# A change to a kernel

A Trainium2 kernel in Tile. Each change is traced through the code before it is run; then its result is given, and at the end why.

## The inputs

From the reference program:

~~~python
D_MODEL = 1024
BATCH = 1
SEQ = 512
DEPTH = 2
HEAD_DIM = 64
ROT_DIM = HEAD_DIM // 4
ROPE_THETA = 500000.0
BLOCK_Q = 128
NORM_EPS = 1e-6
D_FF = 2816
DIL_PAIRS = ((128, 1), (512, 4), (2048, 16))
A_GROUPS = len(DIL_PAIRS)
A_SLOTS = 6
B_HEADS = 8
B_KV = 2
B_REP = B_HEADS // B_KV
CMP_BLOCK = 32
CMP_STRIDE = 16
CMP_HIDDEN = 2 * HEAD_DIM
SEL_BLOCK = 64
N_SELECT = 16
WINDOW = 512
FORCE_SCORE = 1e4
C_HEADS = 6
A_WIDTH = A_SLOTS * HEAD_DIM
B_WIDTH = B_HEADS * HEAD_DIM
C_WIDTH = C_HEADS * HEAD_DIM
MIX_WIDTH = A_WIDTH + B_WIDTH + C_WIDTH
A_IN = 3 * A_GROUPS * A_WIDTH
B_Q_IN = B_WIDTH
B_KV_IN = 3 * 2 * B_KV * HEAD_DIM
B_GATE_IN = 3 * B_HEADS
B_IN = B_Q_IN + B_KV_IN + B_GATE_IN
C_IN = 3 * C_WIDTH
IN_WIDTH = A_IN + B_IN + C_IN
kernel_name = 'hybrid_dilated_nsa_stickbreak_macaron'
_drawn_inputs = setup_inputs
def setup_inputs(seed: int = 0) -> dict:
    key = jax.random.key(seed)
    ks = jax.random.split(key, 24)
    def nrm(k, shape, fan_in):
        return jax.random.normal(k, shape, jnp.float32) * (fan_in ** -0.5)
    def gain(k, shape):
        return 1.0 + 0.01 * jax.random.normal(k, shape, jnp.float32)
    L = DEPTH
    x = jax.random.normal(ks[0], (BATCH, SEQ, D_MODEL), jnp.float32)
    offset = jax.random.randint(ks[1], (BATCH, 1), 0, 1024)
    positions = (offset + jnp.arange(SEQ, dtype=jnp.int32)[None, :]).astype(jnp.int32)
    return {
        'x': x,
        'positions': positions,
        'norm_ffn1': gain(ks[2], (L, D_MODEL)),
        'ffn1_w1': nrm(ks[3], (L, D_MODEL, D_FF), D_MODEL),
        'ffn1_w3': nrm(ks[4], (L, D_MODEL, D_FF), D_MODEL),
        'ffn1_w2': nrm(ks[5], (L, D_FF, D_MODEL), D_FF),
        'norm_mix': gain(ks[6], (L, D_MODEL)),
        'w_in': nrm(ks[7], (L, D_MODEL, IN_WIDTH), D_MODEL),
        'cmp_pe_k': 0.1 * jax.random.normal(ks[8], (L, CMP_BLOCK, HEAD_DIM), jnp.float32),
        'cmp_w1_k': nrm(ks[9], (L, CMP_BLOCK * HEAD_DIM, CMP_HIDDEN), CMP_BLOCK * HEAD_DIM),
        'cmp_w2_k': nrm(ks[10], (L, CMP_HIDDEN, HEAD_DIM), CMP_HIDDEN),
        'cmp_pe_v': 0.1 * jax.random.normal(ks[11], (L, CMP_BLOCK, HEAD_DIM), jnp.float32),
        'cmp_w1_v': nrm(ks[12], (L, CMP_BLOCK * HEAD_DIM, CMP_HIDDEN), CMP_BLOCK * HEAD_DIM),
        'cmp_w2_v': nrm(ks[13], (L, CMP_HIDDEN, HEAD_DIM), CMP_HIDDEN),
        'w_gate': nrm(ks[14], (L, D_MODEL, 3 * D_MODEL), D_MODEL),
        'w_up': nrm(ks[15], (L, MIX_WIDTH, D_MODEL), B_WIDTH),
        'w_out': nrm(ks[16], (L, D_MODEL, D_MODEL), D_MODEL),
        'norm_ffn2': gain(ks[17], (L, D_MODEL)),
        'ffn2_w1': nrm(ks[18], (L, D_MODEL, D_FF), D_MODEL),
        'ffn2_w3': nrm(ks[19], (L, D_MODEL, D_FF), D_MODEL),
        'ffn2_w2': nrm(ks[20], (L, D_FF, D_MODEL), D_FF),
        'norm_final': gain(ks[21], (D_MODEL,)),
    }
def setup_inputs(seed=0):
    import zlib
    import numpy as np
    out = dict(_drawn_inputs(seed))
    spreads = {}
    factors = {'norm_ffn1': 8.0,
     'norm_mix': 8.0,
     'cmp_pe_k': 8.0,
     'cmp_pe_v': 14.064,
     'norm_ffn2': 8.0,
     'norm_final': 30.101}
    for name, (base, spread) in spreads.items():
        noise = np.random.default_rng([zlib.crc32(name.encode()), seed]).standard_normal(out[name].shape)
        drawn = base * np.exp(spread * noise) if base else spread * noise
        out[name] = jnp.asarray(drawn.astype(out[name].dtype))
    for name, factor in factors.items():
        out[name] = (out[name] * factor).astype(out[name].dtype)
    return out
~~~

## The kernel

This version passes the check below. Parts that the changes do not touch are left out, as marked.

~~~python
from collections import deque
from contextlib import ExitStack
import concourse.bass as bass
import concourse.tile as tile
from concourse import mybir
from concourse._compat import with_exitstack
F32 = mybir.dt.float32
F32R = mybir.dt.float32r
I32 = mybir.dt.int32
AF = mybir.ActivationFunctionType
ALU = mybir.AluOpType
AX = mybir.AxisListType
S = 512
# ... lines 14 to 20 stand in the diff
EPS = 1e-6
NEG = -1.0e30
INV_FREQ = (1.0, 0.1939227432012558, 0.03760603070259094, 0.007292664609849453, 0.0014142135623842478,
            0.00027424818836152554, 5.3182957344688475e-05, 1.0313385246263351e-05)
MAGIC = 12582912.0
CHUNK = 1024
def _split(v, bits, parts):
    import math
    out = []
    for _ in range(parts - 1):
        if v == 0.0:
            out.append(0.0)
            continue
        e = math.floor(math.log2(abs(v)))
        q = 2.0 ** (e - bits + 1)
        p = math.trunc(v / q) * q
        out.append(p)
        v -= p
    out.append(v)
    return out
class Unit:
    def __init__(self, make, need=None, gap=0.0, tiles=0, pt=False):
        self.make, self.need, self.gap, self.tiles, self.pt = make, need, gap, tiles, pt
        self.t_fin = self.p_fin = not pt
        self.due, self.kind = 0.0, ""
class Trunk:
    def __init__(self, ctx, tc, ins, out):
        self.ctx, self.tc, self.nc, self.ins, self.out = ctx, tc, tc.nc, ins, out
        self.done, self.over, self.obs = set(), set(), {}
# ... lines 50 to 56 left out
        self.wp = pool("wp", bufs=2)
        self.dp = pool("dp", bufs=2, space=bass.MemoryType.DRAM)
        self.acc_p = pool("acc", bufs=4, space=PS)
        self.s_p = pool("sps", bufs=1, space=PS)
        self.t_p = pool("tps", bufs=2, space=PS)
        self.o_p = pool("ops", bufs=1, space=PS)
    def mm(self, out, lhsT, rhs, start, stop, **kw):
        n = 1
        for d in rhs.shape[1:]:
            n *= d
        if rhs.dtype == F32R and n >= 256:
            self.clock += n / 2.4
        else:
            self.clock += max(200.0, 4 * n / 2.4)
        self.nc.tensor.matmul(out, lhsT, rhs, start=start, stop=stop, **kw)
    def acc(self):
        return self.acc_p.tile([128, 512], F32, tag="acc", name="acc")
    def sps(self):
        return self.s_p.tile([128, 512], F32, tag="s", name="sps")
    def tps(self):
        return self.t_p.tile([128, 512], F32, tag="t", name="tps")
    def ops(self):
        return self.o_p.tile([128, 512], F32, tag="o", name="ops")
# ... lines 80 to 95 left out
    def load_x(self, gi):
# ... lines 97 to 100 left out
        for i, nm in enumerate(("norm_ffn1", "norm_mix", "norm_ffn2")):
# ... lines 102 to 113 left out
        self.G = self.ctile([128, 120], F32, "G")
        ps = self.tps()
        self.transpose(ps[:, :120], gr[:120, :])
        nc.vector.tensor_copy(self.G, ps[:, :120])
        self.h, self.gh, self.gl, self.normed = [], [], [], gi
        pss = []
        for k in range(KD):
            ps = (self.acc, self.acc, self.acc, self.acc, self.tps, self.tps, self.sps, self.ops)[k]()
# ... lines 122 to 138 left out
    def after_traced(self):
        st = ExitStack()
        for e in (mybir.EngineType.DVE, mybir.EngineType.Pool, mybir.EngineType.Activation):
            last = next((i for i in reversed(self.nc.cur_bb.bb.instructions) if i.engine == e), None)
            if last is not None:
                st.enter_context(self.tc.issue_after(last))
        return st
    def mix_constants(self):
        nc = self.nc
        ct = self.ctile
        with self.tc.tile_pool(name="cw", bufs=1) as cw:
            def W(name, shape=(128, 64)):
# ... lines 151 to 184 left out
            for m, step in ((a1, 4096.0), (a2, 4096.0 * 1024.0)):
# ... lines 186 to 190 left out
                p3 = _split(phi, 12, 3)
# ... lines 192 to 243 left out
    def stat_add(self, k, h, square=None, stream=False, pin=False):
        nc = self.nc
        first = k == 0
        if first:
            self.ss = self.rp.tile([128, 512], F32, tag="ss", name="ss", bufs=1)
        t = self.ss if first else self.rp.tile([128, 512], F32, tag="hr", name="sq", bufs=2)
        if square:
            i = nc.scalar.activation(t, h, AF.Square)
            if pin:
                self.tc.keep_in_program_order(i)
        else:
            nc.gpsimd.tensor_tensor(t, h, h, op=ALU.mult)
        if not first:
            (nc.vector if stream else nc.gpsimd).tensor_tensor(self.ss, self.ss, t, op=ALU.add)
    def rstd(self, dil=False):
        nc = self.nc
        ps = self.tps()
# ... lines 261 to 266 left out
        ms, r, t, rq = tile_("ms"), tile_("r"), tile_("rt"), tile_("rq")
# ... lines 268 to 270 left out
        nc.vector.tensor_tensor(t, ms, r, op=ALU.mult)
# ... lines 272 to 277 left out
    def rbcast(self):
        nc = self.nc
        ps = self.tps()
# ... lines 281 to 283 left out
        self.Rb = self.rp.tile([128, 512], F32, tag="Rb", name="Rb", bufs=1)
        nc.scalar.activation(self.Rb, ps, AF.Copy)
    def scaled(self, k, src, gi, pin=False):
        nc = self.nc
        g = self.G[:, gi * 8 + k:gi * 8 + k + 1]
        hi = self.gp.tile([128, 512], F32R, tag="gh", name="gh")
        lo = self.gp.tile([128, 512], F32R, tag="gl", name="gl")
        i = nc.scalar.activation(hi, src, AF.Copy, scale=g)
        if pin:
            self.tc.keep_in_program_order(i)
        nc.vector.scalar_tensor_tensor(lo, src, g, hi.bitcast(F32), op0=ALU.mult, op1=ALU.subtract)
        self.gh.append(hi)
        self.gl.append(lo)
    def norm(self, gi):
        if self.normed == gi:
            return
        self.normed, self.gh, self.gl = gi, [], []
        for k in range(KD):
            self.scaled(k, self.h[k], gi)
    def wsplit(self, srcs, nk, n):
        nc = self.nc
        m = nk * n
        raw = self.wp.tile([128, CHUNK], F32, tag="raw", name="raw", bufs=3)
        v = raw[:, :m].rearrange("p (k c) -> p k c", k=nk)
        for c0, cn, src in srcs:
            nc.sync.dma_start(v[:, :, c0:c0 + cn], src.rearrange("(k p) c -> p k c", p=128))
        his, los = [], []
        kk = CHUNK // 2 // n
        for k in range(0, nk, kk):
            x = v[:, k:min(k + kk, nk)]
            hi, lo = self.wtiles(x.shape[1], n)
            nc.scalar.activation(hi, x, AF.Copy)
            nc.vector.tensor_tensor(lo, x, hi.bitcast(F32), op=ALU.subtract)
# ... lines 317 to 319 left out
    def wtiles(self, k, n):
        return [self.wp.tile([128, CHUNK // 2], F32R, tag=t, name=t, bufs=4)[:, :k * n]
                .rearrange("p (k c) -> p k c", k=k) for t in ("whi", "wlo")]
    def wload(self, src, nk, n):
        raw = self.wp.tile([128, CHUNK], F32, tag="raw", name="raw", bufs=3)
        v = raw[:, :nk * n].rearrange("p (k c) -> p k c", k=nk)
        self.nc.sync.dma_start(v, src.rearrange("(k p) c -> p k c", p=128))
        return v
    def start_stream(self, *queues):
        self.queues = [[iter(q), None] for q in queues]
        self.nsplit = 0
        self.job = self.cur = self.run = self.rest = None
        self.fetch()
    def fetch(self):
        self.cur = None
        e = self.job and next(self.job, None)
        if not e:
            self.job = None
            for q in self.queues:
                if q[1] is None:
                    q[1] = next(q[0], None)
                if q[1] and (q[1][0] is None or q[1][0]()):
# ... lines 342 to 347 left out
    def later(self, n=99):
        while n and self.rest:
            if next(self.rest, 1):
                self.rest = None
            n -= 1
    def step(self):
        if self.run is None:
            if self.cur is None:
                self.fetch()
                if self.cur is None:
                    return False
            use, w, n = self.cur
            self.fetch()
            self.later(n)
            self.run = use(*w)
# ... lines 363 to 365 left out
    def until(self, cond):
        while not cond():
            if not self.step():
                raise RuntimeError("the stream of weights is stuck")
    def weave(self, units):
# ... lines 371 to 378 left out
        def resume(u):
            r = next(u.gen, None)
            if r is None:
                act.remove(u)
            else:
                u.kind, u.due = r[0], self.clock + r[1]
        while pend or act:
            u = next((u for i, u in enumerate(act) if u.due <= self.clock and may(i)), None)
            if u is not None:
                resume(u)
                continue
            p = pend[0] if pend and len(act) < 7 and (pend[0].need is None or pend[0].need()) and (
                sum(a.tiles for a in act) + pend[0].tiles <= 6) else None
            if p is not None and self.clock >= launch:
                pend.popleft()
                p.gen = p.make(p)
                act.append(p)
                launch = self.clock + p.gap
                resume(p)
                continue
            if self.step():
                continue
            times = [u.due for i, u in enumerate(act) if may(i)] + ([launch] if p is not None else [])
# ... lines 402 to 408 stand in the diff
            for ci, kn in enumerate(kcuts):
                def use(hi, lo, k0=k0, kn=kn, ci=ci):
# ... lines 411 to 417 stand in the diff
                            cs = slice(j * 128, (j + 1) * 128)
                            for k in range(kj, min(kj + 2, kn)):
                                g = k0 + k
                                self.mm(p, hi[k][:, cs], xh[g], start=(g == 0), stop=False)
                                self.mm(p, hi[k][:, cs], xl[g], start=False, stop=False)
                                self.mm(p, lo[k][:, cs], xh[g], start=False, stop=(g == nk - 1))
                                if each and g == nk - 1:
                                    each(j, p)
                                if k < kn - 1 or j == 0:
                                    yield 0
                    if ci < len(after) and after[ci]:
                        after[ci]()
                    if post and k0 + kn == nk:
                        post(ps)
                    yield 1
# ... lines 433 to 454 stand in the diff
            st["fp"] = st["cm"].__enter__()
        def finished():
# ... lines 457 to 747 stand in the diff
        n = sum(w for _, w in cols)
        ps = []
        tok = (lambda t, j: t.rearrange("p (m c) -> p c m", c=4)[:, j, :]) if dil else (
            lambda t, j: t[:, j * 128:(j + 1) * 128])
        def entries():
            for ci, k0 in enumerate(range(0, KD, kn)):
                srcs, o = [], 0
                for c, w in cols:
                    srcs.append((o, w, W[k0 * 128:(k0 + kn) * 128, c:c + w]))
                    o += w
                def use(hi, lo, k0=k0, ci=ci):
                    if k0 == 0:
                        if pre:
                            pre()
                        ps.extend(self.acc() for _ in range(4))
                    for j in range(4):
                        p = ps[j][:, :n]
                        for k in range(kn):
                            g = k0 + k
                            xh, xl = tok(self.gh[g], j), tok(self.gl[g], j)
                            self.mm(p, xh, hi[k], start=(g == 0), stop=False)
                            self.mm(p, xl, hi[k], start=False, stop=False)
                            self.mm(p, xh, lo[k], start=False, stop=(g == KD - 1))
                            if k < kn - 1:
                                yield 0
                        if k0 + kn == KD:
                            evac(j, ps[j])
                        if j < 3:
                            yield 0
                    if ci < len(after) and after[ci]:
                        after[ci]()
                    if k0 + kn == KD and post:
                        post()
                    yield 1
                yield srcs, kn, n, use
        return ready, entries()
    def rope(self, x, dil, H):
        nc = self.nc
        c0 = 4 if dil else 0
        shp = [128, 4, H, 16]
        cos = self.cos[:, c0:c0 + 4, None, :].to_broadcast(shp)
        sin = self.sin[:, c0:c0 + 4, None, :].to_broadcast(shp)
        ta, tb = self.et("ra"), self.et("rb")
        a = ta[:, :64 * H].rearrange("p (t h d) -> p t h d", t=4, h=H)
        b = tb[:, :64 * H].rearrange("p (t h d) -> p t h d", t=4, h=H)
# ... lines 793 to 795 left out
        nc.gpsimd.tensor_tensor(x[:, :, :, 0:8], a[:, :, :, 0:8], b[:, :, :, 8:16], op=ALU.subtract)
        nc.gpsimd.tensor_tensor(x[:, :, :, 8:16], a[:, :, :, 8:16], b[:, :, :, 0:8], op=ALU.add)
    def st(self, dt, name):
        return self.mp.tile([128, 512], dt, tag="st", name=name, bufs=12)
    def trans4(self, view):
        ps = self.tps()
# ... lines 802 to 804 left out
    def q_stacks(self, view):
        nc = self.nc
        ps = self.trans4(view)
        out = []
        for h in range(2):
            t = self.st(F32R, "qs")
            own = slice(64 * h, 64 * h + 64)
            oth = slice(64 - 64 * h, 128 - 64 * h)
            nc.scalar.activation(t[own], ps[own], AF.Copy)
            nc.vector.tensor_tensor(t[oth], ps[own], t[own].bitcast(F32), op=ALU.subtract)
            out.append(t)
        return out
    def k_dup(self, view):
        nc = self.nc
        ps = self.trans4(view)
        hi, lo = self.st(F32R, "kh"), self.st(F32R, "kl")
        nc.scalar.activation(hi, ps, AF.Copy)
        nc.vector.tensor_tensor(lo, ps, hi.bitcast(F32), op=ALU.subtract)
        return hi, lo
    def scores(self, ps, q, k, i, n):
        self.mm(ps, q[:, i * 128:(i + 1) * 128], k[0][:, :n], start=True, stop=False)
        self.mm(ps, q[:, i * 128:(i + 1) * 128], k[1][:, :n], start=False, stop=True)
    def v_split(self, V2, j, ps, heads, r):
        nc = self.nc
        src = ps.rearrange("p (h d) -> p h d", d=64)
        hi, lo = V2[:, j, :heads, 0:64], V2[:, j, :heads, 64:128]
        nc.scalar.activation(hi, src, AF.Copy, scale=r)
        nc.vector.scalar_tensor_tensor(lo, src, r, hi.bitcast(F32), op0=ALU.mult, op1=ALU.subtract)
    def attend(self, U, u, q, k, chain, V2, h, O, new, first, last, end):
        nc = self.nc
        es = []
        if u == 0:
            ps, e = self.sps(), self.et("e")
# ... lines 838 to 842 left out
        else:
            for i in (2, 3):
                n = 128 * (i + 1)
                ps, e = self.sps(), self.et("e")
# ... lines 847 to 854 left out
        for b in range(0, len(blocks), 2):
            T = self.tps()
# ... lines 857 to 864 left out
            else:
                c0 = 0
# ... lines 867 to 873 left out
        U.t_fin = True
# ... lines 875 to 886 left out
        U.p_fin = True
# ... lines 888 to 895 left out
        hi = self.mp.tile([128, 512], F32R, tag="oh", name="oh", bufs=5)
        lo = self.mp.tile([128, 512], F32R, tag="ol", name="ol", bufs=5)
        nc.scalar.activation(hi, src, AF.Copy)
        nc.vector.tensor_tensor(lo, src, hi.bitcast(F32), op=ALU.subtract)
        return hi, lo
    def c_inputs(self, l, p):
        nc = self.nc
        c = self.cin[p] = {}
        def pre():
# ... lines 905 to 909 left out
        def evac(j, ps):
            r, rq = self.r[:, j:j + 1], self.rq[:, j:j + 1]
            nc.scalar.activation(c["nq"][:, j, :], ps[:, 0:128], AF.Copy, scale=rq)
            nc.scalar.activation(
                c["nk"][:, j, :].rearrange("p (h r d) -> p h r d", h=2, r=2),
                ps[:, 128:256].rearrange("p (h d) -> p h d", h=2)[:, :, None, :].to_broadcast([128, 2, 2, 64]),
                AF.Copy, scale=r)
            self.v_split(c["v"], j, ps[:, 256:384], 2, r)
        return self.project_in(l, [(C_IN0 + t * 384 + p * 128, 128) for t in range(3)], 2, False, evac, pre,
                               lambda: self.done.add(("c", l, p)),
                               after=(None, None, lambda: self.rstd(True), self.rbcast) if p == 0 else ())
# ... lines 921 to 933 left out
    def c_unit(self, l, p, h, u):
# ... lines 935 to 945 left out
        def make(U):
            c = self.cin[p]
            def first(O):
# ... lines 949 to 951 left out
            def end(O):
                if u == 1:
                    if h == 0:
                        c["of"] = self.mp.tile([128, 512], F32, tag="of", name="of", bufs=1)
                    self.head_out(O["t"], h, c["of"])
                    O["free"] = self.clock + 2500
                    if h == 1:
                        self.oc.append(self.o_split(c["of"]))
                        self.done.add(("co", l, p))
                        if p == 2:
                            self.done.add(("cdone", l))
# ... lines 963 to 967 left out
    def gate(self, l, mx, mq, out, ready=None, keep=None):
        nc = self.nc
        def post(ps):
            for j, p in enumerate(ps):
                t = out(j)
                nc.vector.tensor_tensor(t, p, self.Rb, op=ALU.mult)
                nc.scalar.activation(t, t, AF.Tanh, scale=0.5)
                if keep:
                    keep(j, t)
        return self.proj(self.ins["w_gate"][l], 0, (4, 4), mx * D + mq * 256, lambda: (self.gh, self.gl), post,
                         ready=ready)
    def up(self, l, r0, mq, o, post, ready=None, load=None):
# ... lines 980 to 987 left out
        for mq in range(4):
            yield self.gate(l, 2, mq, lambda j, mq=mq: out(j, mq),
                            lambda mq=mq: (("mixing", l) if mq < 4 else ("co", l, 1) if mq < 2 else ("cmp", l)) in self.done)
    def up_first(self, l, o, ready):
        nc = self.nc
        for mq in range(4):
            def post(ps, mq=mq):
                for j in range(2):
                    y = self.y[2 * mq + j]
                    nc.vector.scalar_tensor_tensor(y, y, 1.0, ps[j], op0=ALU.add, op1=ALU.mult)
# ... lines 998 to 1002 left out
        for mq in range(n):
# ... lines 1004 to 1008 left out
    def merge(self, l, mx, r0, o, ready):
        nc = self.nc
        for mq in range(4):
# ... lines 1012 to 1015 left out
            def load(mq=mq, ts=ts):
                for j in range(2):
                    nc.sync.dma_start(out(j, ts), self.gates[mx, mq][:, j, :])
            def post(ps, mq=mq, ts=ts):
                for j in range(2):
                    y = self.y[2 * mq + j]
                    nc.vector.scalar_tensor_tensor(ts[j], ts[j], 1.0, ps[j], op0=ALU.add, op1=ALU.mult)
                    (nc.gpsimd if mx else nc.vector).tensor_tensor(y, y, ts[j], op=ALU.add)
                if mq == 3:
                    self.done.add(("merge", l, mx))
# ... lines 1026 to 1030 left out
    def project_out(self, l):
        nc = self.nc
        yh, yl, h = [], [], []
        def pre():
            for k in range(KD):
                hi = self.gp.tile([128, 512], F32R, tag="gh", name="yh")
                lo = self.gp.tile([128, 512], F32R, tag="gl", name="yl")
# ... lines 1038 to 1041 left out
        for mq in range(4):
            def post(ps, mq=mq):
                for j in range(2):
                    m = 2 * mq + j
                    t = self.rp.tile([128, 512], F32, tag="hr", name="hr", bufs=2)
                    nc.sync.dma_start(t, self.spill[:, m, :])
                    hn = self.hp.tile([128, 512], F32, tag="h", name="h")
                    nc.vector.scalar_tensor_tensor(hn, ps[j], 0.5, t, op0=ALU.mult, op1=ALU.add)
                    h.append(hn)
                    self.stat_add(m, hn)
                if mq == 3:
                    self.h = h
                    self.done.add(("out", l))
            yield self.proj(self.ins["w_out"][l], 0, (4, 4), mq * 256, lambda: (yh, yl), post,
                            pre=pre if mq == 0 else None,
                            ready=lambda: ("merge", l, 0) in self.done and ("merge", l, 1) in self.done)
    def b_inputs(self, l):
# ... lines 1059 to 1062 left out
        def evac_q(j, ps):
            for p in range(4):
                nc.scalar.activation(b["q"][p][:, j, :], ps[:, p * 128:(p + 1) * 128], AF.Copy,
                                     scale=self.rq[:, j:j + 1])
        yield self.project_in(l, [(B_IN0, 512)], 2, False, evac_q, pre_q)
        b["v"], b["k"], b["nk"] = [], [None, None], []
        for br in range(2):
            def pre(br=br):
                if br == 0:
                    b["v"] = [self.mp.tile([128, 4, 2, 128], F32R, tag="v2", name="vb", bufs=3) for _ in range(2)]
                    b["natc"] = self.mp.tile([128, 4, 256], F32, tag="nat", name="natc", bufs=2)
                    b["gl"] = self.mp.tile([128, 4, 24], F32, tag="gl", name="glog", bufs=1)
                b["nk"].append(self.mp.tile([128, 4, 2, 2, 64], F32, tag="nat", name="natk", bufs=2))
            def evac(j, ps, br=br):
                r = self.r[:, j:j + 1]
                if br == 0:
                    nc.scalar.activation(b["natc"][:, j, :], ps[:, 0:256], AF.Copy, scale=r)
                    ps = ps[:, 256:512]
                else:
                    nc.vector.tensor_scalar(b["gl"][:, j, :], ps[:, 256:280], r, None, op0=ALU.mult)
                nc.scalar.activation(b["nk"][br][:, j], ps[:, 0:128].rearrange("p (g d) -> p g d", g=2)[:, :, None, :]
                                     .to_broadcast([128, 2, 2, 64]), AF.Copy, scale=r)
                self.v_split(b["v"][br], j, ps[:, 128:256], 2, r)
            def post(br=br):
                if br == 1:
                    glf = b["gl"].rearrange("p t n -> p (t n)")
                    nc.scalar.activation(glf, glf, AF.Tanh, scale=0.5)
                    nc.vector.tensor_scalar(glf, glf, 0.5, 0.5, op0=ALU.mult, op1=ALU.add)
                    b["g"] = b["gl"].rearrange("p t (h b) -> p t h b", b=3)
                self.done.add(("b", l, br))
            need = (("bk", l, 0),) if br else (("cp", l, 2), ("co", l, 1))
            ready = lambda need=need: all(f in self.done for f in need)
# ... lines 1095 to 1116 left out
    def b_compress(self, l):
        nc, ins = self.nc, self.ins
        def make(U):
            b, mp = self.b, self.mp
            hid = []
            for kv in range(2):
# ... lines 1123 to 1125 left out
                for g in range(2):
# ... lines 1127 to 1130 left out
                    src = x2.rearrange("p (c t) -> p t c", t=16)
# ... lines 1132 to 1134 left out
                w1 = ins[("cmp_w1_k", "cmp_w1_v")[kv]][l]
# ... lines 1136 to 1152 left out
                hd = mp.tile([128, 2, 31], F32, tag=f"hid{kv}", name="hid", bufs=1)
# ... lines 1154 to 1156 left out
            w2 = mp.tile([128, 3, 64], F32, tag="cw2", name="cw2", bufs=1)
# ... lines 1158 to 1231 left out
    def b_unit(self, l, h, br, u):
        nc = self.nc
        pair, hh, g = h // 2, h % 2, h // 4
# ... lines 1235 to 1255 left out
            def end(O):
                if h == 3 and br == 0 and u == 1:
                    self.done.add(("cqfree", l))
                if br == 1 and u == 1:
                    if hh == 0:
                        b["of"] = self.mp.tile([128, 512], F32, tag="of", name="of", bufs=1)
                    self.head_out(O["t"], hh, b["of"])
                    O["free"] = self.clock + 2500
                    if hh == 1:
                        self.ob.append(self.o_split(b["of"]))
                        if h == 7:
                            self.done.add(("bdone", l))
# ... lines 1268 to 1281 left out
            def evac(j, ps, g=g, dil=dil):
                r = self.r[:, 4 * dil + j:4 * dil + j + 1]
                nc.scalar.activation(a["nat"][g][:, j, :], ps[:, 0:256], AF.Copy, scale=r)
                nc.vector.tensor_scalar(a["v"][g][:, j, :], ps[:, 256:384], r, None, op0=ALU.mult)
            def post(g=g, dil=dil):
                self.rope(a["nat"][g].rearrange("p t (h d) -> p t h d", d=64), dil, 4)
                self.done.add(("a", l, p, g))
# ... lines 1289 to 1324 left out
    def a_unit(self, l, p):
        nc = self.nc
        def make(U):
# ... lines 1328 to 1407 left out
            O = self.ops()
# ... lines 1409 to 1449 left out
        src = O.rearrange("p (c m) -> p m c", c=4)
        hv, lv = (t.rearrange("p (m c) -> p m c", c=4) for t in (hi, lo))
        nc.scalar.activation(hv, src, AF.Copy)
        nc.vector.tensor_tensor(lv, src, hv.bitcast(F32), op=ALU.subtract)
# ... lines 1454 to 1515 left out
        self.gb = [self.gp.tile([128, 512], F32, tag="gl", name="gb") for _ in range(2)]
        self.o = [[self.gp.tile([128, 512], F32, tag="gh", name="o") for _ in range(2)] for _ in range(4)]
        self.sm = self.gp.tile([128, 512], F32, tag="gl", name="so")
# ... lines 1519 to 1525 left out
    def part_out(self, mq):
        nc = self.nc
        cs = slice((mq % 2) * 256, (mq % 2) * 256 + 256)
        pss = [self.tps(), self.tps() if mq < 3 else self.sps()]
        for jj in range(2):
            for k in range(2):
                for j in (2 * jj, 2 * jj + 1):
                    c = (j % 2) * 256 + k * 128
                    self.transpose(pss[jj][:, c:c + 128], self.h[2 * mq + k][:, j * 128:(j + 1) * 128])
        for j in range(4):
            sq = self.gp.tile([128, 512], F32, tag="gl", name="sq")[:, 0:256]
            v = pss[j // 2][:, (j % 2) * 256:(j % 2) * 256 + 256]
            nc.scalar.activation(sq, v, AF.Square, accum_out=self.so[:, j, mq:mq + 1])
            if mq < 3:
                nc.vector.tensor_tensor(self.o[j][mq // 2][:, cs], v, self.gb[mq // 2][:, cs], op=ALU.mult)
        return pss
    def finish(self):
        nc = self.nc
        ms, r, t = (self.sm[:, 16 + 4 * i:20 + 4 * i] for i in range(3))
        nc.scalar.activation(t, self.so[:, :, 0], AF.Sqrt)
        pss = self.part_out(3)
        nc.vector.tensor_reduce(ms, self.so, axis=AX.X, op=ALU.add)
# ... lines 1548 to 1550 left out
        nc.vector.tensor_tensor(t, ms, r, op=ALU.mult)
# ... lines 1552 to 1583 left out
        t.start_stream(jobs(), (j for l in range(depth) for j in t.side_jobs(l)))
# ... lines 1585 to 1596 left out
def kernel(**inputs):
# ... lines 1598 to 1603 left out
    for name in _INS:
        a = _np.ascontiguousarray(_np.asarray(inputs[name]))
        arrays[f"in_{name}_dram"] = a
        ins[name] = nc.dram_tensor(f"in_{name}_dram", a.shape, mybir.dt.from_np(a.dtype), kind="ExternalInput").ap()
# ... lines 1608 to 1612 left out
~~~

## The check

Each version is built for the chip and then run in the instruction-level simulator with its race detector on. The run must end, and the outputs must be finite and agree with the reference within bounds. A version can fail by a data race, a semaphore race, a deadlock, NaN or inf, wrong values, a read of memory that it has not written, or a refusal by the build. The simulator fills memory that was never written with NaN and refuses most reads of bytes that still belong to an earlier tile. Tile gives a tile its slot at its first write; tiles of one tag take their slots in the order in which the code first writes them, while other ready work may be reordered; a deadlock over slots is found when the kernel is built.

## Change 1, to the kernel above

~~~diff
--- before.py
+++ after.py
@@ -14,7 +14,6 @@
 D = 1024
 KD = D // 128
 DFF = 2816
-THIRDS = ((0, 6), (6, 8), (14, 8))
 A_IN = 3456
 B_IN0 = A_IN
 C_IN0 = A_IN + 512 + 768 + 24
@@ -402,7 +401,7 @@
             if not times:
                 raise RuntimeError("the units are stuck")
             self.clock = max(self.clock, min(times))
-    def proj(self, W, r0, kcuts, c0, xs, post, pre=None, ready=None, after=(), each=None):
+    def proj(self, W, r0, kcuts, c0, xs, post, pre=None, ready=None, after=(), each=None, banks=None):
         ps, nk = [], sum(kcuts)
         def entries():
             k0 = 0
@@ -411,7 +410,7 @@
                     if k0 == 0:
                         if pre:
                             pre()
-                        ps.extend((self.acc(), self.acc()))
+                        ps.extend(b() for b in banks or (self.acc, self.acc))
                     xh, xl = xs()
                     for kj in range(0, kn, 2):
                         for j, p in enumerate(ps):
@@ -433,22 +432,12 @@
                 yield [(0, 256, W[r0 + k0 * 128:r0 + (k0 + kn) * 128, c0:c0 + 256])], kn, 256, use
                 k0 += kn
         return ready, entries()
-    PRODUCTS = ((0, 0, 0, 0), (4, 4, 0, 1), (1, 1, 1, 0), (6, 2, 1, 1), (3, 3, 2, 0), (5, 5, 2, 1), (2, 6, 3, 0))
-    def act(self, *a, **k):
-        self.nc.scalar.activation(*a, **k)
-    def dve(self, f, *a, **k):
-        getattr(self.nc.vector, f)(*a, **k)
-    def pool(self, f, *a, **k):
-        getattr(self.nc.gpsimd, f)(*a, **k)
     def ffn(self, l, w1, w3, w2, gi, nxt=None):
         nc = self.nc
         w1, w3, w2 = (self.ins[n][l] for n in (w1, w3, w2))
         G = lambda: (self.gh, self.gl)
-        st = {"x": [], "pull": []}
-        seg = THIRDS
-        last_f = seg[-1][0] + seg[-1][1] - 2
-        def pull():
-            st["pull"].pop(0)()
+        st = {"hi": [], "lo": []}
+        banks3 = ((self.tps, self.tps), (self.sps, self.ops))
         def begin():
             self.norm(gi)
             st["cm"] = self.tc.tile_pool(name=f"ffn{gi}", bufs=1)
@@ -457,291 +446,91 @@
             st["cm"].__exit__(None, None, None)
             self.done.add(("ffn", gi))
             self.over.add(("ffn", nxt))
-        def x_pair(p):
-            fp = st["fp"]
-            hi, lo = (fp.tile([128, 4, 256], F32R, tag=f"{t}{p}", name=t, bufs=1) for t in ("xh", "xl"))
-            w = fp.tile([128, 4, 256], F32, tag="w", name="hg", bufs=1)
-            T = fp.tile([128, 4, 256], F32, tag="T", name="T", bufs=1)
-            for j in range(2):
-                k = 2 * p + j
-                self.act(w[:, 2 * j:2 * j + 2].rearrange("p n c -> p (n c)"), self.h[k], AF.Copy,
-                         scale=self.G[:, gi * 8 + k:gi * 8 + k + 1])
-            self.differences(T, w.rearrange("p (a n) c -> p a n c", a=2), self.dve if 1 else self.pool)
-            self.act(hi, T, AF.Copy)
-            self.dve("tensor_tensor", lo, T, hi.bitcast(F32), op=ALU.subtract)
-            st["x"].append(tuple([g[2 * p][:, :256], g[2 * p + 1][:, :256], g[2 * p + 1][:, 256:]] +
-                                 [t[:, i] for i in range(4)] for g, t in ((self.gh, hi), (self.gl, lo))))
-        def w1w(f):
-            return 0 < f < last_f and 336 >> (f // 2) & 1
-        def xhook(i):
-            for p in range(4):
-                if (1, 1, 2, 2)[p] == i:
-                    x_pair(p)
         def job1(f):
             def silu(ps, v):
                 v += [st["fp"].tile([128, 512], F32, tag="a", name="a", bufs=2) for _ in range(2)]
-                src = ps
-                if len(ps) == 4:
-                    yield from self.combine(ps, [t[:, n * 256:n * 256 + 256] for t in v for n in range(2)])
-                    src = v
                 for j in range(2):
-                    self.dve('tensor_tensor', v[j], src[j], self.Rb, op=ALU.mult)
-                    self.act(ps[j], v[j], AF.Tanh, scale=0.5)
+                    nc.vector.tensor_tensor(v[j], ps[j], self.Rb, op=ALU.mult)
+                    nc.scalar.activation(ps[j], v[j], AF.Tanh, scale=0.5)
                 yield 0
                 for j in range(2):
-                    self.dve('scalar_tensor_tensor', v[j], ps[j], 1.0, v[j], op0=ALU.add, op1=ALU.mult)
+                    nc.vector.scalar_tensor_tensor(v[j], ps[j], 1.0, v[j], op0=ALU.add, op1=ALU.mult)
                     nc.gpsimd.tensor_tensor(v[j], v[j], self.Rb, op=ALU.mult)
                     yield j
             def post(ps, v):
                 self.later()
                 self.rest = silu(ps, v)
-                self.later(0 if len(ps) == 4 else 1)
+                self.later(1)
             v = []
             if f == 0:
                 held = []
-                def start():
-                    self.rstd()
-                    xhook(1)
                 def release():
                     self.rbcast()
                     post(held, v)
                     self.later()
-                    xhook(2)
-                    if w1w(2):
-                        pull()
-                return v, self.proj(w1, 0, (4, 4), 0, G, held.extend, pre=begin, after=(lambda: xhook(0), start)), release
+                return v, self.proj(w1, 0, (4, 4), 0, G, held.extend, pre=begin, after=(None, self.rstd)), release
             def half():
-                if f == 2:
-                    xhook(4)
-                if f < last_f and not w1w(f):
-                    pull()
                 if f == 14 and self.first_mix:
                     self.later()
                     self.first_mix = False
                     with self.after_traced():
                         self.mix_constants()
-            if w1w(f):
-                chunks = [(w1, 512 * i, f * 128, 2, 2 * i) for i in range(2)]
-                return v, self.wino(st, [((self.acc,) * 4, chunks, lambda: st["x"], lambda ps: post(ps, v))], True,
-                                    mid=half), None
             return v, self.proj(w1, 0, (4, 4), f * 128, G, lambda ps: post(ps, v), after=(half,)), None
-        def job3(f, v, hid, plain, late, release):
+        def job3(f, v, release):
             def evac(ps):
                 fp = st["fp"]
-                w = fp.tile([128, 2, 2, 256], F32, tag="w", name="w", bufs=1)
-                w2 = [w[:, j].rearrange("p n c -> p (n c)") for j in range(2)]
-                if len(ps) == 4:
-                    yield from self.combine(ps, [w[:, j, n] for j in range(2) for n in range(2)])
-                    ps = w2
+                w = fp.tile([128, 2, 512], F32, tag="w", name="w", bufs=1)
+                hi = fp.tile([128, 2, 512], F32R, tag=f"hh{f}", name="hh")
+                lo = fp.tile([128, 2, 512], F32R, tag=f"hl{f}", name="hl")
                 for j in range(2):
-                    self.dve('scalar_tensor_tensor', w2[j], ps[j], 0.25, v[j], op0=ALU.mult, op1=ALU.mult)
+                    nc.vector.scalar_tensor_tensor(w[:, j], ps[j], 0.25, v[j], op0=ALU.mult, op1=ALU.mult)
+                    nc.scalar.activation(hi[:, j], w[:, j], AF.Copy)
+                    st["hi"].append(hi[:, j])
+                    st["lo"].append(lo[:, j])
                 yield 0
-                hi = fp.tile([128, 7, 256], F32R, tag="hh", name="hh", bufs=4)
-                lo = fp.tile([128, 7, 256], F32R, tag="hl", name="hl", bufs=4)
-                if plain:
-                    parts = [(slice(0, 4), w.rearrange("p a n c -> p (a n) c"))]
-                else:
-                    T = fp.tile([128, 4, 256], F32, tag="T", name="T", bufs=1)
-                    self.differences(T, w, self.dve if late else self.pool)
-                    parts = [(0, w[:, 0, 0]), (slice(1, 3), w[:, 1]), (slice(3, 7), T)]
-                hid.append(([hi[:, i] for i in range(7)], [lo[:, i] for i in range(7)], hi, lo))
-                yield 0
-                for n, (sl, x) in enumerate(parts):
-                    held = None
-                    if n == 2 and not late:
-                        for _ in range(6):
-                            yield 0
-                        held = self.after_traced()
-                    i = nc.scalar.activation(hi[:, sl], x, AF.Copy)
-                    if late:
-                        self.tc.keep_in_program_order(i)
-                    self.dve('tensor_tensor', lo[:, sl], x, hi[:, sl].bitcast(F32), op=ALU.subtract)
-                    if held:
-                        held.close()
-                    yield 0
+                for j in range(2):
+                    nc.vector.tensor_tensor(lo[:, j], w[:, j], hi[:, j].bitcast(F32), op=ALU.subtract)
                 yield 1
             def post(ps):
                 self.later()
-                self.rest = evac(ps)
-                if f == last_f and not plain:
-                    for _ in range(2):
-                        self.later(1)
-                else:
-                    self.later(4 if len(ps) == 4 else 99)
-            if f == 0:
-                def ready():
-                    xhook(3)
-                    pull()
-                return self.proj(w3, 0, (4, 4), 0, G, post, after=(release, ready))
-            if f == last_f:
-                return self.proj(w3, 0, (4, 4), f * 128, G, post, after=((lambda: None) if plain else (lambda: (pull(), pull())),))
-            banks = (self.tps, self.tps, self.sps, self.ops)
-            chunks = [(w3, 512 * i, f * 128, 2, 2 * i) for i in range(2)]
-            return self.wino(st, [(banks, chunks, lambda: st["x"], post)], w1w(f + 2),
-                             None if f == last_f - 2 or w1w(f + 2) else pull)
-        made, jobs = {0: job1(0)}, []
-        for si, (f0, nf) in enumerate(seg):
-            hid, final = [], si == len(seg) - 1
-            plain = nxt is None and final
-            for f in range(f0, f0 + nf, 2):
-                v, j1, release = made.pop(f, None) or job1(f)
-                if f == 0 or f != f0:
-                    jobs.append(j1)
-                jobs.append(job3(f, v, hid, plain, f == f0 + nf - 2, release))
-            if not final:
-                f = f0 + nf
-                made[f] = job1(f)
-                jobs.append(made[f][1])
-            if not plain:
-                jobs.append(self.ffn_out(st, w2, f0, nf, hid, final, nxt, finished))
-                continue
-            for mq in range(4):
+                self.rest = evac(list(ps))
+                self.later(1)
+            return self.proj(w3, 0, (4, 4), f * 128, G, post, after=(release,), banks=banks3[f // 2 % 2])
+        for f in range(0, DFF // 128, 2):
+            v, j1, release = job1(f)
+            yield j1
+            yield job3(f, v, release)
+        cuts = (4, 4, 4, 4, 4, 2)
+        H = lambda: (st["hi"], st["lo"])
+        for mq in range(4):
+            if nxt is None:
                 def each(j, p, mq=mq):
                     m = 2 * mq + j
-                    self.dve('tensor_tensor', self.h[m], p, self.h[m], op=ALU.add)
+                    nc.vector.tensor_tensor(self.h[m], p, self.h[m], op=ALU.add)
                     if m == KD - 1:
                         finished()
-                def xs(hid=hid):
-                    return [[x[i][:, 2 * a:2 * a + 2].rearrange("p n c -> p (n c)") for x in hid for a in range(2)]
-                            for i in (2, 3)]
-                jobs.append(self.proj(w2, f0 * 128, (4, 4), mq * 256, xs, None, each=each, after=(
-                    self.gain_out if mq == 0 else lambda mq=mq: self.part_out(mq - 1),)))
-        yield from jobs
-    def differences(self, T, w, eng):
-        sub = lambda o, x, y: eng("tensor_tensor", o, x, y, op=ALU.subtract)
-        sub(T[:, 0], w[:, 0, 1], w[:, 0, 0])
-        sub(T[:, 1], w[:, 1, 1], T[:, 0])
-        sub(T[:, 2], w[:, 1, 1], w[:, 0, 1])
-        sub(T[:, 3], T[:, 1], w[:, 1, 0])
-    def combine(self, pss, o):
-        nc = self.nc
-        (p1, p6), (p2, p3), (p5, p7), (p4, _) = ((t[:, 0:256], t[:, 256:512]) for t in pss)
-        o0, o1, o2, o3 = o
-        add = lambda o, x, y: self.dve('tensor_tensor', o, x, y, op=ALU.add)
-        self.act(o3, p1, AF.Copy)
-        add(o0, p2, o3)
-        add(o2, p6, o3)
-        yield 0
-        add(o1, p5, o2)
-        add(o1, p3, o1)
-        yield 0
-        add(o3, p7, o2)
-        self.dve('tensor_tensor', o2, o3, p4, op=ALU.subtract)
-        add(o3, p5, o3)
-        yield 0
-    def wino(self, st, groups, onward, end=None, mid=None):
-        nc = self.nc
-        ahead = []
-        def load(c):
-            W, r0, c0, n, _ = c
-            raw = self.wload(W[r0:r0 + n * 256, c0:c0 + 256], 2 * n, 256)
-            S_ = st["fp"].tile([128, 3, 2, 128], F32, tag="S", name="S", bufs=2)[:, :, :n]
-            x = raw.rearrange("p (q a) (b c) -> p q a b c", a=2, b=2)
-            a11, a21, a12, a22 = x[:, :, 0, 0], x[:, :, 0, 1], x[:, :, 1, 0], x[:, :, 1, 1]
-            op = lambda i, y, z, o: nc.gpsimd.tensor_tensor(S_[:, i], y, z, op=o)
-            op(0, a21, a22, ALU.add)
-            op(1, S_[:, 0], a11, ALU.subtract)
-            op(2, a11, a21, ALU.subtract)
-            nc.gpsimd.tensor_tensor(a21, a12, S_[:, 1], op=ALU.subtract)
-            ahead.append((raw, S_))
-        for g in groups:
-            st["pull"].extend(lambda c=c: load(c) for c in g[1])
-        def split(v, S_, q):
-            self.nsplit += 1
-            parts = []
-            for x, kn, n in ((v[:, 2 * q:2 * q + 2], 2, 256), (S_[:, :, q], 3, 128)):
-                if n == 128 and self.nsplit % 2 == 0:
-                    hi, lo = (st["fp"].tile([128, 3, 128], F32R, tag=t, name=t, bufs=1) for t in ("wxh", "wxl"))
-                else:
-                    hi, lo = self.wtiles(kn, n)
-                self.act(hi, x, AF.Copy)
-                self.dve("tensor_tensor", lo, x, hi.bitcast(F32), op=ALU.subtract)
-                parts.append((hi, lo))
-            return tuple([r[:, 0, :128], r[:, 1, :128], r[:, 1, 128:], s[:, 0], s[:, 1], s[:, 2], r[:, 0, 128:]]
-                         for r, s in zip(*parts))
-        def entries():
-            for gi, (banks, chunks, xs, post) in enumerate(groups):
-                pss = []
-                for ci, (_, _, _, n, q0) in enumerate(chunks):
-                    for q in range(n):
-                        first, last = ci == q == 0, ci == len(chunks) - 1 and q == n - 1
-                        def prepare(q=q, n=n):
-                            w = split(*ahead[0], q)
-                            if q == n - 1:
-                                ahead.pop(0)
-                                if onward and st["pull"]:
-                                    st["pull"].pop(0)()
-                            return w
-                        def use(hi, lo, q=q0 + q, pss=pss, first=first, last=last, banks=banks, post=post, xs=xs, gi=gi):
-                            if first:
-                                pss.extend(f() for f in banks)
-                            xh, xl = xs()[q][:2]
-                            for wi, xi, bank, hf in self.PRODUCTS:
-                                o = pss[bank][:, hf * 256:hf * 256 + 256]
-                                self.mm(o, hi[wi], xh[xi], start=first and hf == 0, stop=False, skip_group_check=True)
-                                self.mm(o, hi[wi], xl[xi], start=False, stop=False, skip_group_check=True)
-                                self.mm(o, lo[wi], xh[xi], start=False, stop=last, skip_group_check=True)
-                                yield 0
-                            if first and mid:
-                                mid()
-                            if last:
-                                post(pss)
-                                if gi == len(groups) - 1 and end:
-                                    end()
-                            yield 1
-                        yield None, None, None, use, prepare, 1 if len(groups) == 1 else 3
-        return None, entries()
-    def ffn_out(self, st, W, f0, nf, hid, stats, nxt, finished):
-        np = nf // 2
-        groups = []
-        for mq in range(4):
-            def post(pss, mq=mq):
+                after = (self.gain_out if mq == 0 else lambda mq=mq: self.part_out(mq - 1),)
+                yield self.proj(w2, 0, cuts, mq * 256, H, None, each=each, after=after)
+                continue
+            def post(ps, mq=mq):
                 self.later()
-                self.rest = self.ffn_add(st, mq, pss, stats, nxt, finished)
-                while stats and mq == 3 and ("ffn", nxt) not in self.over:
+                self.rest = self.ffn_add(mq, list(ps), nxt, finished)
+                while mq == 3 and ("ffn", nxt) not in self.over:
                     self.later(1)
-            banks = (self.acc,) * 4 if (mq + stats) % 2 else (self.tps, self.tps, self.sps, self.ops)
-            chunks = [(W, (f0 + 2 * q) * 128, mq * 256, min(2, np - q), q) for q in range(0, np, 2)]
-            groups.append((banks, chunks, lambda: hid, post))
-        return self.wino(st, groups, True)
-    def ffn_add(self, st, mq, pss, stats, nxt, finished):
-        nc = self.nc
-        (p1, p6), (p2, p3), (p5, p7), (p4, _) = ((t[:, 0:256], t[:, 256:512]) for t in pss)
-        (h11, h12), (h21, h22) = ((h[:, 0:256], h[:, 256:512]) for h in self.h[2 * mq:2 * mq + 2])
-        U = st["fp"].tile([128, 4, 256], F32, tag="T", name="U", bufs=1)
-        u1, u2, u3, u4 = (U[:, i] for i in range(4))
-        add = lambda o, x, y: nc.vector.tensor_tensor(o, x, y, op=ALU.add)
-        padd = lambda o, x, y: nc.gpsimd.tensor_tensor(o, x, y, op=ALU.add)
-        nc.scalar.activation(u1, p1, AF.Copy)
-        add(h11, p2, h11)
-        yield 0
-        add(u2, p6, u1)
-        padd(h11, h11, u1)
-        yield 0
-        add(u4, p5, u2)
-        yield 0
-        add(h12, p3, h12)
-        padd(h12, h12, u4)
-        yield 0
-        add(u3, p7, u2)
-        yield 0
-        nc.vector.tensor_tensor(h21, h21, p4, op=ALU.subtract)
-        padd(h21, h21, u3)
-        yield 0
-        add(h22, p5, h22)
-        padd(h22, h22, u3)
-        if stats:
-            if mq == 3:
-                finished()
-                for _ in range(2):
-                    yield 0
-            for m in (2 * mq, 2 * mq + 1):
-                yield 0
-                self.stat_add(m, self.h[m], nc.scalar, True, True)
-                if nxt is not None:
-                    if m == 0:
-                        self.normed, self.gh, self.gl = nxt, [], []
-                    self.scaled(m, self.h[m], nxt, True)
+            yield self.proj(w2, 0, cuts, mq * 256, H, post)
+    def ffn_add(self, mq, ps, nxt, finished):
+        nc = self.nc
+        ms = (2 * mq, 2 * mq + 1)
+        for m, p in zip(ms, ps):
+            nc.vector.tensor_tensor(self.h[m], p, self.h[m], op=ALU.add)
+        if mq == 3:
+            finished()
+        for m in ms:
+            yield 0
+            self.stat_add(m, self.h[m], nc.scalar, True, True)
+            if m == 0:
+                self.normed, self.gh, self.gl = nxt, [], []
+            self.scaled(m, self.h[m], nxt, True)
         yield 1
     def project_in(self, l, cols, kn, dil, evac, pre=None, post=None, ready=None, after=()):
         W = self.ins["w_in"][l]
~~~

### Trace

1. Hunks in order.
 - `THIRDS` removed: a constant only.
 - `proj` gains `banks=None`; `ps.extend(b() for b in banks or (self.acc, self.acc))` selects the PSUM tags for the two accumulators.
 - `PRODUCTS`, `act`, `dve`, `pool` removed; `st` becomes `{"hi": [], "lo": []}`; `banks3 = ((self.tps, self.tps), (self.sps, self.ops))` is added.
 - `x_pair`, `w1w`, `xhook` removed, with tags `xh*`, `xl*`, `T`.
 - `job1`: always two accumulators; for `f == 0` it uses `after=(None, self.rstd)` and a `release` that calls `rbcast`.
 - `job3`: new evacuation into `hh{f}`/`hl{f}`; `after=(release,)`, `banks=banks3[f // 2 % 2]`.
 - Job order: `job1`, `job3` for each f in 0, 2, ..., 20, then four `w2` products with cuts (4,4,4,4,4,2).
 - `differences`, `combine`, `wino`, `ffn_out` removed; `ffn_add` is rewritten without `U`.

2. Space in the `ffn` pool. `hh{f}` is 2*512*4 = 4096 bytes per partition, and there are eleven f values: 11*4096 for `hh`, the same for `hl`, 90112 bytes. `w` is 4096 and `a` is 2*2048 = 4096. Sum 98304 bytes. Before: `xh`/`xl` 8*4096 = 32768, `w` and `T` 8192, `hh`/`hl` 8*7168 = 57344, `a` 4096, `S` 2*3072 = 6144, `wxh`/`wxl` 3072. Sum 111616 bytes. The pool shrinks by 13312 bytes, so no growth to worry about.

3. PSUM count: `acc` 4 banks, `s` 1, `t` 2, `o` 1, which is all 8. Each tile is 512 fp32 = 2 KiB, one bank. Each product holds two whole tiles, so `start=(g == 0)` for each is alone in its bank; the Trainium skill's PSUM page says a first matmul clears the written bits of its whole bank, and no second group shares it here. No accumulation fault.

4. Indices of the w2 product. `sum(cuts)` = 22, and `st["hi"]` receives two entries for each of eleven f values, 22 in all. The last chunk has k0 = 20, kn = 2, g = 20 and 21, and `stop=(g == nk - 1)` meets g = 21. With kn = 2, `range(0, 2, 2)` gives one trip. The lists are filled before the first yield in `evac`, and `post` calls `self.later(1)` at once. The counts agree.

5. Is `lo` of f = 20 written before it is read? Its subtraction stands after the first `yield 0` of `evac`. `step` calls `self.later(n)` before each `use`, and g = 20 is reached only in the sixth chunk. The value of n for these entries is in the omitted part of `fetch`; any n of at least one advances the evacuation well before that chunk.

6. First trip, f = 0, `job1(0)`. Chunk 0 calls `begin`, then `self.acc()` twice. Chunk 1 ends with `self.rstd`, which takes one `tps` tile and finishes with it in its own operations. Then `post` is `held.extend`: the two `acc` banks stay held. `v` is still empty, because `silu` has not run.

7. `job3(0)`, chunk 0. `f // 2 % 2` is 0, so `banks` is `(self.tps, self.tps)`. The line `ps.extend(...)` makes two `tps` tiles, here T0 and T1. The loop `for kj in range(0, kn, 2): for j, p in enumerate(ps)` writes both: kj = 0 issues j = 0 then j = 1 with g = 0 as the start. By the end of chunk 0 both tiles have had their first write, so both slots of tag `t` (`self.t_p = pool("tps", bufs=2, space=PS)`) belong to them, and both sums are open until g = 7 in chunk 1 and need a later read.

8. Still in chunk 0, `after[0]` is `release`. It calls `self.rbcast()`, whose second line is `ps = self.tps()`: a third tile, T2, of the same tag. The three lines that fill it are omitted, but `nc.scalar.activation(self.Rb, ps, AF.Copy)` reads it, so it must be written first. T2 needs the slot of T0 or T1. Question: can T0 be freed without T2?

9. The readers of T0 and T1 are in `evac`: `nc.vector.scalar_tensor_tensor(w[:, j], ps[j], 0.25, v[j], op0=ALU.mult, op1=ALU.mult)`. It also reads `v[j]`. `v[j]` is written in `silu` by `nc.vector.tensor_tensor(v[j], ps[j], self.Rb, op=ALU.mult)`. `silu` is started inside `release` by `post(held, v)`, after `rbcast`, and so reads the `Rb` just produced from T2. The cycle is: T2 waits for T0's slot; T0 is released after `evac`; `evac` waits for `v`; `v` waits for `Rb`; `Rb` waits for T2.

10. Could reordering break the cycle? Tiles of one tag are first written in the order of the code, and T0 and T1 are written in chunk 0 before `release` runs. T2 therefore cannot take a slot ahead of them. Could `v` use an older `Rb`? `self.Rb = self.rp.tile(...)` is rebound in `rbcast` before `silu` reads it, so the dependency is on the new tile.

11. The previous version had `self.proj(w3, 0, (4, 4), 0, G, post, after=(release, ready))` for f = 0, with the default `acc` pair. Four `acc` slots carried `held` and the two w3 sums, leaving `t` free for `rbcast`. The alternating `banks3` now removes that room exactly at f = 0; f = 2 would take `sps` and `ops`.

12. Remaining places. `ffn_add` adds on VectorE with one PSUM operand `p` and an SBUF `self.h[m]`, legal. `evac` reads `ps[j]` and SBUF `v[j]`, also legal. The last FFN's `part_out` takes two `tps` while the w2 products hold `acc`; no slot conflict appears there. Removed names may have callers among omitted lines, which cannot be decided here.

13. Weighing: the cycle over the two `t` slots arises in the first FFN at f = 0, on every schedule, before any value is produced. The expected outcome is that scheduling finds T2 unable to get a slot and reports a deadlock when the kernel is built.

Verdict before the run: it deadlocks (chance of passing: 3 in 100).

### Result

The version deadlocked.

~~~text
DeadlockException: Deadlock detected!
Tile tps_362 (needed by I-363, InstMatmult from kernel.py::70) is waiting for a slot of tag 't' of pool 'tps' (bufs=2); all of that tag's slots are held by tps_336, tps_337.
Tile whi_422 (needed by I-424, InstActivation from kernel.py::314) is waiting for a slot of tag 'whi' (without tag= or offset=, a tile's tag is its name) of pool 'wp' (bufs=4); all of that tag's slots are held by whi_328, whi_332, whi_381, whi_385.
Tile raw_538 (needed by I-539, InstDMACopy from kernel.py::308) is waiting for a slot of tag 'raw' (without tag= or offset=, a tile's tag is its name) of pool 'wp' (bufs=3); all of that tag's slots are held by raw_420, raw_458, raw_498.
If the tiles on a line above must be live at the same time, raise bufs= for their tag or give some of them another tag.
  line 1398, in kernel: with _tile.TileContext(nc) as tc:
~~~

## Trying a fix

Steps 7 to 9 found this fault: `tps_336` and `tps_337` are the two open w3 sums, and `tps_362` is the tile of `rbcast`. The waits of `whi_422` and `raw_538` likely follow from it. At f = 0 the sums need banks outside tag `t`.

~~~diff
--- before.py
+++ after.py
@@ -438,5 +438,5 @@
         G = lambda: (self.gh, self.gl)
         st = {"hi": [], "lo": []}
-        banks3 = ((self.tps, self.tps), (self.sps, self.ops))
+        banks3 = ((self.sps, self.ops), (self.tps, self.tps))
         def begin():
             self.norm(gi)
~~~

At f = 0 the w3 sums take tags `s` and `o`, so `rbcast` finds a free slot of `t`, `Rb` reaches `silu`, and `evac` follows. The alternation stays; f = 2 takes both `tps` slots after `rbcast`. f = 20 now uses `s` and `o`, read before the w2 sums in `acc`. No space is added. The risks are an earlier user of `s` or `o` still live, or a second fault in left-out lines; both look small. Chance of passing: 87 in 100.

The patched version passed the check.

The run confirms that the swapped pairs build and that the whole version passes the check; the patched version was not run on a chip. The patch cures the fault: `rbcast` no longer has to wait for a w3 sum. It keeps the alternation of `banks3` and gives up no part of the change. It does not show which of the left-out lines bear on the `s` and `o` banks, only that no fault arose there. No other printed place needs mending.

## Why change 1 failed

The rule that decides the case comes from the check's text: tiles of one tag are first written in the order of the code, so the tile of `rbcast` cannot go before the two open sums. Before the change the w3 product at f = 0 took the default `acc` pair, which left tag `t` to `rbcast`. At f = 2 `release` is None, so the `t` pair is safe there.

On a chip. The build stops while the instructions are being ordered, so no program exists and nothing reaches a chip.

The trace in hindsight. The verdict before the run was right. Steps 7 to 9 decided it, and step 10 closed the escape through reordering. Step 5 rested on the omitted value of n in `fetch`, and step 6 on the omitted body of `rstd`; step 12 left callers of the removed names open. The patched version, which differs only in the order of `banks3`, settles that none of these fails the check.

To carry over. When a change moves accumulators to another tag, list every tile of that tag that the code first writes between their first write and their evacuation, in hooks too. Where the tag has too few slots for all of them, check whether the evacuation needs a value made through such a tile, or work that a fixed engine order (`manual_schedule`) puts behind that tile's first write.
